# A change to a kernel

A Trainium2 kernel in Tile. Each change is traced through the code before it is run; then its result is given, and at the end why.

## The inputs

From the reference program:

~~~python
D_MODEL = 1024
BATCH = 1
SEQ = 512
DEPTH = 1
N_META = 16
A_HEADS = 4
A_DK = 64
A_DV = 2 * A_DK
B_HEADS = 4
B_DQ = 128
B_DC = 256
B_DV = 128
IDX_HEADS = 8
IDX_DIM = 64
IDX_TOPK_MAX = 256
REL_BUCKETS = 32
REL_MAX_DIST = 128
N_BIAS_HEADS = A_HEADS + B_HEADS
D_FF = 2816
Q_BLOCK = 128
EPS = 1e-6
A_SCALE = A_DK ** -0.5
B_SCALE = B_DC ** -0.5
IN_SIZES = (
    A_HEADS * 2 * A_DK,
    A_HEADS * 2 * A_DK,
    A_HEADS * A_DV,
    B_HEADS * B_DQ,
    B_DC,
    IDX_HEADS * IDX_DIM,
    IDX_DIM,
    IDX_HEADS,
)
N_IN = sum(IN_SIZES)
IN_SPLITS = [int(v) for v in np.cumsum(IN_SIZES)[:-1]]
D_MIX = A_HEADS * A_DV + B_HEADS * B_DV
kernel_name = 'hymba_diffattn_dsa_macaron'
_drawn_inputs = setup_inputs
def setup_inputs(seed: int = 0) -> dict:
    key = jax.random.key(seed)
    ks = jax.random.split(key, 32)
    f32 = jnp.float32
    def nrm(k, shape, scale):
        return jax.random.normal(k, shape, f32) * scale
    def gain(k, shape):
        return 1.0 + 0.02 * jax.random.normal(k, shape, f32)
    L = DEPTH
    return {
        'x': nrm(ks[0], (BATCH, SEQ, D_MODEL), 1.0),
        'meta_tokens': nrm(ks[1], (N_META, D_MODEL), 1.0),
        'rel_bias': nrm(ks[2], (REL_BUCKETS, N_BIAS_HEADS), 0.1),
        'ffn1_norm': gain(ks[3], (L, D_MODEL)),
        'ffn1_w_gate': nrm(ks[4], (L, D_MODEL, D_FF), D_MODEL ** -0.5),
        'ffn1_w_up': nrm(ks[5], (L, D_MODEL, D_FF), D_MODEL ** -0.5),
        'ffn1_w_down': nrm(ks[6], (L, D_FF, D_MODEL), D_FF ** -0.5),
        'mix_norm': gain(ks[7], (L, D_MODEL)),
        'w_in': nrm(ks[8], (L, D_MODEL, N_IN), D_MODEL ** -0.5),
        'a_q_norm': gain(ks[9], (L, A_DK)),
        'a_k_norm': gain(ks[10], (L, A_DK)),
        'a_lambda_q1': nrm(ks[11], (L, A_DK), 0.1),
        'a_lambda_k1': nrm(ks[12], (L, A_DK), 0.1),
        'a_lambda_q2': nrm(ks[13], (L, A_DK), 0.1),
        'a_lambda_k2': nrm(ks[14], (L, A_DK), 0.1),
        'a_subln': gain(ks[15], (L, A_DV)),
        'b_kv_norm': gain(ks[16], (L, B_DC)),
        'b_w_uk': nrm(ks[17], (L, B_HEADS, B_DQ, B_DC), B_DQ ** -0.5),
        'b_q_norm': gain(ks[18], (L, B_DC)),
        'b_w_uv': nrm(ks[19], (L, B_HEADS, B_DC, B_DV), B_DC ** -0.5),
        'w_out': nrm(ks[20], (L, D_MIX, D_MODEL), D_MIX ** -0.5),
        'ffn2_norm': gain(ks[21], (L, D_MODEL)),
        'ffn2_w_gate': nrm(ks[22], (L, D_MODEL, D_FF), D_MODEL ** -0.5),
        'ffn2_w_up': nrm(ks[23], (L, D_MODEL, D_FF), D_MODEL ** -0.5),
        'ffn2_w_down': nrm(ks[24], (L, D_FF, D_MODEL), D_FF ** -0.5),
    }
def setup_inputs(seed=0):
    import zlib
    import numpy as np
    out = dict(_drawn_inputs(seed))
    spreads = {}
    factors = {'ffn1_norm': 4.708,
     'mix_norm': 2.72,
     'a_q_norm': 5.233,
     'a_k_norm': 5.195,
     'a_lambda_k2': 3.114,
     'a_subln': 36.935,
     'b_kv_norm': 8.0,
     'b_q_norm': 8.0,
     'ffn2_norm': 22.063,
     'rel_bias': 5.934,
     'a_lambda_k1': 2.895}
    for name, (base, spread) in spreads.items():
        noise = np.random.default_rng([zlib.crc32(name.encode()), seed]).standard_normal(out[name].shape)
        drawn = base * np.exp(spread * noise) if base else spread * noise
        out[name] = __import__('jax').numpy.asarray(drawn.astype(out[name].dtype))
    for name, factor in factors.items():
        out[name] = (out[name] * factor).astype(out[name].dtype)
    return out
~~~

## The kernel

This version passes the check below. Parts that the changes do not touch are left out, as marked.

~~~python
import math
from contextlib import ExitStack
import numpy as np
import concourse.bass as bass
import concourse.tile as tile
from concourse import mybir
from concourse.act_sets import SETS
from concourse.masks import make_identity
from concourse._compat import with_exitstack
F32 = mybir.dt.float32
F32R = mybir.dt.float32r
AF = mybir.ActivationFunctionType
OP = mybir.AluOpType
AX = mybir.AxisListType
P = 128
D = 1024
KC = D // P
DFF = 2816
NF = DFF // P
SEQ = 512
META = 16
T = SEQ + META
NQ = SEQ // P
A_H = 4
DK = 64
B_H = 4
DC = 256
I_H = 8
I_D = 64
TOPK = min(256, SEQ // 4)
EPS = 1e-6
BIG = 1e30
BUCKETS = 32
MAX_DIST = 128
ETAB = T + P
LOG_EXP = [i for i, x in enumerate(SETS) if x.name == "natural_log_exp_and_others"][0]
LAM_INIT = 0.8 - 0.6 * math.exp(-0.3 * 0)
WSLOT = 4 * 264
MARK = lambda label: None
O_QA, O_KA, O_VA, O_QB, O_CKV, O_IQ, O_IK, O_IW = 0, 512, 1024, 1536, 2048, 2304, 2816, 2880
G_F1, G_MIX, G_F2, G_SUB, G_BQ, G_AQ, G_AK, G_N = 0, 8, 16, 24, 25, 27, 28, 29
def f32(ap):
    return ap.bitcast(F32)
def kts(t):
    return META + P * (t + 1)
class Weights:
    def __init__(self, nc, pool, blocks):
        self.nc, self.pool, self.blocks = nc, pool, blocks
        self.raw, self.parts = {}, {}
        self.low = nc.vector
        self.limit = len(blocks)
        self.nload = self.nconv = self.nget = 0
    def load(self):
        i = self.nload
        if i >= min(len(self.blocks), self.limit):
            return
        self.nload += 1
        b = self.blocks[i]
        t = self.pool.tile([P, WSLOT], F32, tag="raw", bufs=3, name=f"wr{i}")
        self.nc.sync.dma_start(t[:, : b.shape[1]], b)
        self.raw[i] = t
    def conv(self, low=None):
        i = self.nconv
        if i >= len(self.blocks):
            return
        while self.nload <= i:
            self.load()
        self.nconv += 1
        n = self.blocks[i].shape[1]
        r = self.raw.pop(i)
        hi = self.pool.tile([P, WSLOT], F32R, tag="whi", bufs=2, name=f"wh{i}")
        lo = self.pool.tile([P, WSLOT], F32R, tag="wlo", bufs=2, name=f"wl{i}")
        self.nc.scalar.activation(hi[:, :n], r[:, :n], AF.Copy)
        (low or self.low).tensor_sub(lo[:, :n], r[:, :n], f32(hi[:, :n]))
        self.parts[i] = (hi, lo)
        self.load()
    def get(self, ahead=True):
        i = self.nget
        self.nget += 1
        while self.nconv <= i:
            self.conv()
        if ahead:
            while self.nconv <= i + 1 and self.nconv < len(self.blocks):
                self.conv()
        return self.parts.pop(i)
@with_exitstack
def layer(ctx: ExitStack, tc: tile.TileContext, xT, gcols, kvg, lamv, rel, onehot,
          w1g, w1u, w1d, w2g, w2u, w2d, win_t, win_n, win_c, uk, uv, wo, out, dbg=None):
    nc = tc.nc
    PE, V, A, G = nc.tensor, nc.vector, nc.scalar, nc.gpsimd
    ctx.enter_context(tc.manual_schedule())
    pool = ctx.enter_context(tc.tile_pool(name="sb", bufs=1))
    wpool = ctx.enter_context(tc.tile_pool(name="wts", bufs=1))
    small = ctx.enter_context(tc.tile_pool(name="small", bufs=4))
    pp = ctx.enter_context(tc.tile_pool(name="ps", bufs=1, space=bass.MemoryType.PSUM))
    dram = ctx.enter_context(tc.tile_pool(name="dram", bufs=1, space=bass.MemoryType.DRAM))
    def pa(name):
        return pp.tile([P, 2, 512], F32, tag="pa", bufs=3, name=name)
    def pb(name):
        return pp.tile([P, 512], F32, tag="pb", bufs=2, name=name)
    def dump(name, ap):
        if dbg and name in dbg:
            nc.sync.dma_start(dbg[name], ap)
    h = pool.tile([P, KC, T], F32, name="h")
    hg = pool.tile([P, 2 * KC * T], F32R, name="hg")
    hgh = hg[:, : KC * T].rearrange("p (c t) -> p c t", c=KC)
    hgl = hg[:, KC * T:].rearrange("p (c t) -> p c t", c=KC)
    AR = pool.tile([P, 2 * NF * T + 32], F32R, name="AR")
    FA = pool.tile([P, 6624], F32, name="FA")
    R = pool.tile([P, T], F32, name="R")
    sqr = pool.tile([P, 2, T], F32R, name="sqr")
    Rn = pool.tile([P, 5], F32, name="Rn")
    score_off = [0, 144, 144 + 272, 144 + 272 + 400]
    scores = [FA[:, score_off[t]: score_off[t] + kts(t)] for t in range(NQ)]
    sqs, vv = FA[:, 0:T], FA[:, T: 2 * T]
    TT = [FA[:, 1344 + i * T: 1344 + (i + 1) * T] for i in range(2)]
    tmp = [FA[:, 2400 + i * T: 2400 + (i + 1) * T] for i in range(6)]
    TB = [FA[:, 5568 + i * T: 5568 + (i + 1) * T] for i in range(2)]
    blocks = []
# ... lines 120 to 128 left out
    blocks += [uk, uv]
    n_before_wo = len(blocks)
    blocks += [wo[m] for m in range(KC)]
    for wg, wu, wd in ((w2g, w2u, w2d),):
        for f in range(NF):
            blocks += [wg[f], wu[f]]
        for m in range(KC):
            blocks += [wd[m][:, 0:1024], wd[m][:, 1024:2048], wd[m][:, 2048:2816]]
    ws = Weights(nc, wpool, blocks)
    gc = pool.tile([P, G_N], F32, name="gc")
    nc.sync.dma_start(gc, gcols)
    ws.load()
    for m in range(KC):
        nc.scalar.dma_start(h[:, m, :], xT[:, m, :])
    ws.load()
    ident = pool.tile([P, P], F32, name="ident")
    make_identity(nc, ident)
    onesr = pool.tile([P, P], F32R, name="onesr")
    epst = pool.tile([P, 1], F32, name="epst")
    G.memset(epst, EPS)
    onef = TT[0]
    V.memset(onef[:, :P], 1.0)
    V.tensor_copy(onesr, onef[:, :P])
    def rsqrt_start(o, ss, n):
        A.activation(o, ss, AF.Ln, scale=1.0 / n, bias=epst)
        A.activation(o, o, AF.Exp, scale=-0.5)
    def rsqrt_refine(o, ss, n, w):
        V.scalar_tensor_tensor(w, ss, n * EPS, o, op0=OP.add, op1=OP.mult)
        V.scalar_tensor_tensor(w, w, -0.5 / n, o, op0=OP.mult, op1=OP.mult)
        V.scalar_tensor_tensor(o, w, 1.5, o, op0=OP.add, op1=OP.mult)
    def rsqrt_small(ss, n):
        shp = [P, ss.shape[1]]
        y = small.tile(shp, F32, tag=f"ry{shp[1]}", bufs=2, name="ry")
        w = small.tile(shp, F32, tag=f"rw{shp[1]}", bufs=2, name="rw")
        rsqrt_start(y, ss, n)
        rsqrt_refine(y, ss, n, w)
        return y
    def log_exp_tables():
        A.add_instruction(mybir.InstLoadActFuncSet(
            act_func_set_id=LOG_EXP, name=nc.get_next_instruction_name(),
            engine=mybir.EngineType.Activation, ins=[], outs=[]))
    def halves(ap, n):
        return ap.rearrange("p (a b) -> p a b", a=2) if n > 512 else ap
    def split_h(m, goff, c0):
        g = gc[:, goff + m: goff + m + 1]
        A.activation(hgh[:, m, c0:], h[:, m, c0:], AF.Copy, scale=g)
        V.scalar_tensor_tensor(hgl[:, m, c0:], h[:, m, c0:], g, f32(hgh[:, m, c0:]),
                               op0=OP.mult, op1=OP.subtract)
        if m == 0:
            A.activation(sqs[:, c0:], h[:, m, c0:], AF.Square)
        else:
            t = TT[m % 2]
            A.activation(t[:, c0:], h[:, m, c0:], AF.Square)
            G.tensor_add(sqs[:, c0:], sqs[:, c0:], t[:, c0:])
    def rms_total(goff, c0):
        A.activation(sqr[:, 0, c0:], sqs[:, c0:], AF.Copy)
        V.tensor_sub(sqr[:, 1, c0:], sqs[:, c0:], f32(sqr[:, 0, c0:]))
        n = T - c0
        ps = pa("rms")
        if goff != G_F1:
            log_exp_tables()
        if n > 512:
            for i in range(2):
                for k in range(2):
                    PE.matmul(ps[:, i, : T // 2], onesr, sqr[:, k, i * (T // 2): (i + 1) * (T // 2)],
                              start=(k == 0), stop=(k == 1))
            src = ps[:, :, : T // 2]
        else:
            for k in range(2):
                PE.matmul(ps[:, 0, :n], onesr, sqr[:, k, c0:], start=(k == 0), stop=(k == 1))
            src = ps[:, 0, :n]
        Rv = halves(R[:, c0:], n)
        rsqrt_start(Rv, src, D)
        rsqrt_refine(Rv, src, D, halves(TT[0][:, c0:], n))
    kvgt = pool.tile([P, DC], F32, name="kvgt")
    lam = pool.tile([P, 1], F32, name="lam")
    gk = pool.tile([P, 1], F32, name="gk")
    gb = pool.tile([P, 2], F32, name="gb")
    gs = pool.tile([P, 1], F32, name="gs")
    dtab = dram.tile([I_H + 1, ETAB], F32, name="dtab")
    drep = dram.tile([I_H + 1, P, ETAB], F32, name="drep")
    oh = FA[:, 5568: 5568 + ETAB]
    rb = small.tile([BUCKETS + 1, I_H + 1], F32, tag="rb", bufs=1, name="rb")
# ... lines 212 to 216 left out
    G.dma_start(kvgt, bass.AP(tensor=kvg.tensor, offset=kvg.offset, ap=[[0, P], [1, DC]]))
    G.dma_start(lt, bass.AP(tensor=lamv.tensor, offset=lamv.offset, ap=[[0, P], [DK, 4], [1, DK]]))
    def mixer_constants():
        lsum = small.tile([P, 2], F32, tag="lsum", bufs=1, name="lsum")
        V.tensor_mul(lt[:, 0:2, :], lt[:, 0:2, :], lt[:, 2:4, :])
        V.reduce_sum(lsum, lt[:, 0:2, :], axis=AX.X)
        lexp = small.tile([P, 2], F32, tag="lexp", bufs=1, name="lexp")
# ... lines 224 to 229 left out
    def bias_table():
# ... lines 231 to 238 left out
        G.dma_start(drep, bass.AP(tensor=dtab.tensor, offset=dtab.offset,
                                  ap=[[ETAB, I_H + 1], [0, P], [1, ETAB]]))
    def load_bias(dst, hd):
        G.dma_start(dst, bass.AP(tensor=drep.tensor, offset=drep.offset + hd * P * ETAB + P - 1,
                                 ap=[[ETAB - 1, P], [1, T]]))
    def bias_win(tt, t):
        return tt[:, P * (NQ - 1 - t): T]
    log_exp_tables()
# ... lines 247 to 250 left out
    def ffn(goff_next, c0, after_first, post_extra):
        n = T - c0
        gh, gl = AR[:, : NF * T], AR[:, NF * T: 2 * NF * T]
        gh = gh.rearrange("p (c t) -> p c t", c=NF)
        gl = gl.rearrange("p (c t) -> p c t", c=NF)
        cols = [(0, T // 2), (T // 2, T)] if n > 512 else [(c0, T)]
        def pv(ps):
            return ps[:, :, : T // 2] if n > 512 else ps[:, 0, :n]
        def mm(ps, wh, wl, nk, xh, xl, k0, ktot):
            wh = wh[:, : nk * P].rearrange("p (k m) -> p k m", k=nk)
            wl = wl[:, : nk * P].rearrange("p (k m) -> p k m", k=nk)
            for k in range(nk):
                kk = k0 + k
                for p_, (w, x) in enumerate(((wh, xh), (wh, xl), (wl, xh))):
                    for i, (a, b) in enumerate(cols):
                        PE.matmul(ps[:, i, : b - a], w[:, k, :], x[:, kk, a:b],
                                  start=(kk == 0 and p_ == 0), stop=(kk == ktot - 1 and p_ == 2))
        for f in range(NF):
            pg = pa(f"g{f}")
            mm(pg, *ws.get(), KC, hgh, hgl, 0, KC)
            if f == 0:
                after_first()
            if f == 3 and goff_next is not None:
                bias_table()
            pu = pa(f"u{f}")
            mm(pu, *ws.get(), KC, hgh, hgl, 0, KC)
            b3 = (f % 2) * 3
            t, s, u = (halves(tmp[b3 + i][:, :n], n) for i in range(3))
            Rv = halves(R[:, c0:], n)
            V.tensor_mul(t, pv(pg), Rv)
            A.activation(s, t, AF.Silu)
            V.tensor_mul(u, pv(pu), Rv)
            V.tensor_mul(u, s, u)
            uf = tmp[b3 + 2][:, :n]
            A.activation(gh[:, f, c0:], uf, AF.Copy)
            V.tensor_sub(gl[:, f, c0:], uf, f32(gh[:, f, c0:]))
        MARK("down")
        for m in range(KC):
            pd = pa(f"d{m}")
            for k0, nk in ((0, 8), (8, 8), (16, 6)):
                mm(pd, *ws.get(), nk, gh, gl, k0, NF)
            hm = halves(h[:, m, c0:], n)
            V.scalar_tensor_tensor(hm, pv(pd), 0.5, hm, op0=OP.mult, op1=OP.add)
            post_extra(m)
    hsave = dram.tile([P, KC, SEQ], F32, name="hsave")
    def post1(m):
        split_h(m, G_MIX, 0)
        nc.sync.dma_start(hsave[:, m, :], h[:, m, META:])
    MARK("ffn1")
    ffn(G_MIX, 0, lambda: rms_total(G_F1, 0), post1)
    for m in range(KC):
        dump(f"h1_{m}", h[:, m, :])
    qb = [AR[:, i * 1024: (i + 1) * 1024] for i in range(4)]
    qbh, qbl = [q[:, :512] for q in qb], [q[:, 512:] for q in qb]
    iqh, iql = qbh, qbl
    SL = 4096
    slot = [AR[:, SL + i * 2080: SL + (i + 1) * 2080] for i in range(4)]
    kh, kl = [s[:, 0:T] for s in slot], [s[:, T: 2 * T] for s in slot]
    qh, ql = [s[:, 1056: 1568] for s in slot], [s[:, 1568: 2080] for s in slot]
    ikh, ikl = slot[3][:, 0:T], slot[3][:, T: 2 * T]
    qlh = [s[:, 0:1024].rearrange("p (c t) -> p c t", c=2) for s in slot]
    qll = [s[:, 1024:2048].rearrange("p (c t) -> p c t", c=2) for s in slot]
    VA = SL + 4 * 2080
    vah = AR[:, VA: VA + 2560].rearrange("p (j d) -> p j d", j=5)
    val = AR[:, VA + 2560: VA + 5120].rearrange("p (j d) -> p j d", j=5)
    CN = VA + 5120
    cnh = AR[:, CN: CN + 1280].rearrange("p (j d) -> p j d", j=5)
    cnl = AR[:, CN + 1280: CN + 2560].rearrange("p (j d) -> p j d", j=5)
    cth = AR[:, CN + 2560: CN + 3616].rearrange("p (c t) -> p c t", c=2)
    ctl = AR[:, CN + 3616: CN + 4672].rearrange("p (c t) -> p c t", c=2)
    oh_, ol_ = [None] * 8, [None] * 8
    for i in range(4):
        oh_[i], ol_[i] = qbh[i], qbl[i]
        oh_[4 + i], ol_[4 + i] = slot[i][:, 0:512], slot[i][:, 512:1024]
    aTh = [hg[:, i * 4096: i * 4096 + 2048].rearrange("p (c t) -> p c t", c=4) for i in range(2)]
    aTl = [hg[:, i * 4096 + 2048: i * 4096 + 4096].rearrange("p (c t) -> p c t", c=4) for i in range(2)]
    def tok(j):
        return (0, P) if j == 0 else (META + P * (j - 1), META + P * j)
    pe_q, dve_q = [], []
    credit = [0.0]
    def fill(npe, us):
        for _ in range(npe):
            if pe_q:
                pe_q.pop(0)()
        credit[0] = min(credit[0] + us, 4.0) if dve_q else 0.0
        while dve_q and credit[0] > 0:
            cost, f = dve_q.pop(0)
            credit[0] -= cost
            f()
    def proj_t(ps, full):
        wh, wl = ws.get()
        wh = wh[:, :1024].rearrange("p (k m) -> p k m", k=KC)
        wl = wl[:, :1024].rearrange("p (k m) -> p k m", k=KC)
        cols = [(0, T // 2), (T // 2, T)] if full else [(META, T)]
        for k in range(KC):
            for p_, (w, x) in enumerate(((wh, hgh), (wh, hgl), (wl, hgh))):
                for i, (a, b) in enumerate(cols):
                    o = ps[:, i, : b - a] if full else ps[:, : b - a]
                    PE.matmul(o, w[:, k, :], x[:, k, a:b], start=(k == 0 and p_ == 0),
                              stop=(k == KC - 1 and p_ == 2))
    def split_ps(hi, lo, src):
        A.activation(hi, src, AF.Copy)
        V.tensor_sub(lo, src, f32(hi))
    MARK("iq/ik")
    ws.low = G
    ws.limit = n_before_wo
# ... lines 357 to 377 left out
    wq = pool.tile([P, NQ, I_H], F32, name="wq")
    cau = TT[1]
    load_bias(cau, I_H)
    load_bias(TT[0], 0)
    def natural(tiles, n, evac, nfill, mid=None):
        wn = [None, None]
        pts = {}
        for s in range(2):
            wh, wl = ws.get()
            wh = wh[:, : 4 * n].rearrange("p (k m) -> p k m", k=4)
            wl = wl[:, : 4 * n].rearrange("p (k m) -> p k m", k=4)
            if s == 1 and mid is not None:
                mid()
            for x, j in enumerate(tiles):
                if s == 0 and x % 2 == 0:
                    pts[x // 2] = pa("nat")
                ps = pts[x // 2][:, x % 2, :n]
                a, b = tok(j)
                for k in range(4):
                    kk = s * 4 + k
                    for p_, (w, xx) in enumerate(((wh, hgh), (wh, hgl), (wl, hgh))):
                        PE.matmul(ps, xx[:, kk, a:b], w[:, k, :], start=(kk == 0 and p_ == 0),
                                  stop=(kk == KC - 1 and p_ == 2))
                if s == 1:
                    evac(x, j, ps)
                fill(*nfill)
    def dots_unit(t, hd):
        c, b = hd // 2, 64 * (hd % 2)
        K = kts(t)
# ... lines 407 to 424 left out
    def topk_round(t):
        m8 = small.tile([P, 8], F32, tag="m8", name="m8")
        V.max(m8, scores[t])
        V.match_replace(scores[t], m8, scores[t], -3e38)
    def topk_mask(t):
        V.tensor_scalar(scores[t], scores[t], -2e38, BIG, op0=OP.is_gt, op1=OP.mult)
    css = small.tile([P, 5], F32, tag="css", bufs=1, name="css")
    craw = FA[:, 2400 + 2 * T: 2400 + 2 * T + 5 * DC].rearrange("p (j d) -> p j d", j=5)
    def ckv_evac(x, j, ps):
        rn = Rn[:, j: j + 1]
        if j > 0:
            V.tensor_scalar(wq[:, j - 1, :], ps[:, DC: DC + I_H], rn, rn, op0=OP.mult, op1=OP.mult)
            V.tensor_scalar_mul(wq[:, j - 1, :], wq[:, j - 1, :], I_H ** -0.5)
        A.activation(craw[:, j, :], ps[:, :DC], AF.Copy, scale=rn)
        sq = tmp[5][:, 0:DC]
        A.activation(sq, craw[:, j, :], AF.Square, accum_out=css[:, j: j + 1])
# ... lines 441 to 443 left out
        for hd in range(I_H):
            pe_q.append(lambda t=t, hd=hd: dots_unit(t, hd))
    def ckv_norm():
        rc = rsqrt_small(css, DC)
        for j in range(5):
            V.scalar_tensor_tensor(craw[:, j, :], craw[:, j, :], rc[:, j: j + 1], kvgt,
                                   op0=OP.mult, op1=OP.mult)
        A.activation(cnh, craw, AF.Copy)
        V.tensor_sub(cnl, craw, f32(cnh))
    def ckv_finish():
        for c in range(2):
            transposes(lambda j, nr: craw[:nr, j, c * P: (c + 1) * P], cth[:, c, :], ctl[:, c, :], None)
    def transposes(src, dh, dl, gain, tiles=(0, 1, 2, 3, 4)):
# ... lines 457 to 473 left out
    kss = small.tile([P, 20], F32, tag="kss", bufs=1, name="kss")
    def head_evac(x, j, ps):
        rn = Rn[:, j: j + 1]
        A.activation(kraw[:, x, :], ps, AF.Copy, scale=rn)
        sq = tmp[5][:, 0:DC]
        A.activation(sq, ps, AF.Square, scale=rn)
        V.reduce_sum(kss[:, 4 * x: 4 * x + 4], sq.rearrange("p (g d) -> p g d", g=4), axis=AX.X)
    def heads_norm(nt):
        rk = rsqrt_small(kss[:, : 4 * nt], DK)
        kv_ = kraw[:, :nt, :].rearrange("p j (g d) -> p (j g) d", g=4)
        V.tensor_mul(kv_, kv_, rk[:, :, None].to_broadcast([P, 4 * nt, DK]))
    def heads_finish(g, nt, dh, dl, gain):
        off = 0 if nt == 5 else 1
        for i in range(2):
            hd = 2 * g + i
            transposes(lambda j, nr: kraw[:nr, j - off, i * P: (i + 1) * P], dh[hd], dl[hd], gain,
                       (0, 1, 2, 3, 4) if nt == 5 else (1, 2, 3, 4))
    def va_evac(g):
        def f(x, j, ps):
            rn = Rn[:, j: j + 1]
            o = vah[:, j, g * DC: (g + 1) * DC]
            A.activation(o, ps, AF.Copy, scale=rn)
            V.scalar_tensor_tensor(val[:, j, g * DC: (g + 1) * DC], ps, rn, f32(o),
                                   op0=OP.mult, op1=OP.subtract)
# ... lines 498 to 503 left out
    MARK("ka")
    natural(all5, DC, head_evac, (1, 0.9))
    heads_norm(5)
    natural(all5, DC, head_evac, (1, 0.9), lambda: heads_finish(0, 5, kh, kl, gk))
    while pe_q:
        fill(1, 0)
    heads_norm(5)
    MARK("qa")
    natural(q4, DC, head_evac, (1, 0.9), lambda: heads_finish(1, 5, kh, kl, gk))
    heads_norm(4)
    natural(q4, DC, head_evac, (1, 0.9), lambda: heads_finish(0, 4, qh, ql, None))
    heads_norm(4)
    MARK("qb")
    for c in range(4):
        ps = pb(f"qb{c}")
        proj_t(ps, False)
        if c == 0:
            heads_finish(1, 4, qh, ql, None)
        split_ps(qbh[c], qbl[c], ps)
        fill(0, 4.0)
    MARK("att")
    ukh, ukl = ws.get(ahead=False)
    uvh, uvl = ws.get(ahead=False)
    ukh, ukl = (w[:, :1024].rearrange("p (h c) -> p h c", h=B_H) for w in (ukh, ukl))
    uvh, uvl = (w[:, :1024].rearrange("p (h c d) -> p h c d", h=B_H, c=2) for w in (uvh, uvl))
    xr = [wpool.tile([P, WSLOT], F32R, tag="raw", bufs=3, name=f"xr{i}") for i in range(3)]
    olh, oll = (x[:, :1024].rearrange("p (c t) -> p c t", c=2) for x in xr[1:])
    MB = CN + 4672
    aM = [(xr[0][:META, 0:512], xr[0][:META, 512:1024]), (AR[:META, MB: MB + 512], AR[:META, MB + 512: MB + 1024])]
    aMh, aMl = [m[0] for m in aM], [m[1] for m in aM]
    units = []
    for hd in ((0, 0), (0, 1), (1, 0), (0, 2), (1, 1), (0, 3), (1, 2), (1, 3)):
        units += [(hd[0], hd[1], t) for t in range(NQ)]
    st = {}
    sbuf = tmp + [h[:, 5, :], h[:, 6, :]]
    def u_scores(i):
        kind, hd, t = units[i]
        K = kts(t)
        if t == 1 and i + 3 < len(units):
            load_bias(TT[(i // 4 + 1) % 2], units[i + 3][1] + A_H * units[i + 3][0])
        bt = bias_win(TT[(i // 4) % 2], t)
        if kind == 1:
            tb = TB[i % 2][:, :K]
            G.tensor_add(tb, bt, scores[t])
            bt = tb
        big = K > 512
        parts = [(0, K // 2), (K // 2, K)] if big else [(0, K)]
        sm = []
        nm = 2 if kind == 0 else 1
        ps = None
        for m in range(nm):
            if ps is None or big:
                ps = pa(f"s{i}")
            for x, (a, b) in enumerate(parts):
                o = ps[:, x if big else m, : b - a]
                if kind == 0:
                    r0 = 64 * m
                    for p_, (l, r) in enumerate(((qh, kh), (qh, kl), (ql, kh))):
                        PE.matmul(o, l[hd][r0: r0 + 64, t * P: (t + 1) * P], r[hd][r0: r0 + 64, a:b],
                                  start=(p_ == 0), stop=(p_ == 2))
                else:
                    for c in range(2):
                        for p_, (l, r) in enumerate(((qlh, cth), (qlh, ctl), (qll, cth))):
                            PE.matmul(o, l[hd][:, c, t * P: (t + 1) * P], r[:, c, a:b],
                                      start=(c == 0 and p_ == 0), stop=(c == 1 and p_ == 2))
            sv = ps[:, :, : K // 2] if big else ps[:, m, :K]
            s = sbuf[(i % 4) * 2 + m][:, :K]
            mn = small.tile([P, 1], F32, tag=f"mn{m}", name="mn")
            V.tensor_tensor_reduce(out=halves(s, K), in0=sv, in1=halves(bt, K), scale=1.0, scalar=3e38,
                                   op0=OP.add, op1=OP.min, accum_out=mn)
            sm.append((s, mn))
        sums = small.tile([P, 2], F32, tag="sums", name="sums")
        for m, (s, mn) in enumerate(sm):
            A.activation(s, s, AF.Exp, scale=-1.0, bias=mn, accum_out=sums[:, m: m + 1])
        st[i] = (sm, sums)
    def u_norm(i):
        kind, hd, t = units[i]
        sm, sums = st[i]
        nm = len(sm)
        rs = small.tile([P, 2], F32, tag="rs", name="rs")
        V.reciprocal(rs[:, :nm], sums[:, :nm])
        s0 = sm[0][0]
        if kind == 0:
            s1 = sm[1][0]
            c1 = small.tile([P, 1], F32, tag="c1", name="c1")
            V.tensor_mul(c1, rs[:, 1:2], lam)
            G.tensor_scalar_mul(s1, s1, c1)
            V.scalar_tensor_tensor(s0, s0, rs[:, 0:1], s1, op0=OP.mult, op1=OP.subtract)
        else:
            V.tensor_scalar_mul(s0, s0, rs[:, 0:1])
    def u_trans(i):
        kind, hd, t = units[i]
        b = (i // 4) % 2
        s0 = st[i][0][0][0]
        pt = pa(f"t{i}")
        PE.transpose(pt[:META, 1, :P], s0[:, :META], ident)
        for c in range(t + 1):
            PE.transpose(pt[:, 0, c * P: (c + 1) * P], s0[:, META + c * P: META + (c + 1) * P], ident)
        tc_ = slice(t * P, (t + 1) * P)
        A.activation(aMh[b][:, tc_], pt[:META, 1, :P], AF.Copy)
        pc = pt[:, 0, : (t + 1) * P].rearrange("p (c q) -> p c q", c=t + 1)
        A.activation(aTh[b][:, : t + 1, tc_], pc, AF.Copy)
        st[i] = (pt, pc)
    def u_low(i):
        t, b = units[i][2], (i // 4) % 2
        pt, pc = st.pop(i)
        tc_ = slice(t * P, (t + 1) * P)
        V.tensor_sub(aMl[b][:, tc_], pt[:META, 1, :P], f32(aMh[b][:, tc_]))
        V.tensor_sub(aTl[b][:, : t + 1, tc_], pc, f32(aTh[b][:, : t + 1, tc_]))
    def values(o, vh, vl, d0, b):
        seq = []
        for p_ in range(3):
            v, a = ((vh, aMh[b]), (vh, aMl[b]), (vl, aMh[b]))[p_]
            seq.append((o, v[:META, 0, d0: d0 + P], a))
        for c in range(NQ):
            for p_ in range(3):
                v, a = ((vh, aTh[b]), (vh, aTl[b]), (vl, aTh[b]))[p_]
                seq.append((o[:, c * P:], v[:, c + 1, d0: d0 + P], a[:, c, c * P:]))
        for x, (oo, l, r) in enumerate(seq):
            PE.matmul(oo, l, r, start=(x == 0), stop=(x == len(seq) - 1))
    vv_a, vv_b, vv_c = (h[:, i, :SEQ] for i in range(3))
    qlraw = h[:, 3:5, :].rearrange("p a t -> p (a t)")[:, :1024].rearrange("p (t c) -> p t c", t=NQ)
    def head_a(hd, b):
        o = pb("oa")
        values(o, vah, val, hd * P, b)
        A.activation(vv_a, o, AF.Square)
        A.activation(sqr[:, 0, :SEQ], vv_a, AF.Copy)
        G.tensor_sub(sqr[:, 1, :SEQ], vv_a, f32(sqr[:, 0, :SEQ]))
        def mean():
            ms = pb("ms")
            for k in range(2):
                PE.matmul(ms, onesr, sqr[:, k, :SEQ], start=(k == 0), stop=(k == 1))
            rsqrt_start(vv_b, ms, P)
            def finish():
                rsqrt_refine(vv_b, ms, P, vv_c)
                V.scalar_tensor_tensor(vv_b, o, gs, vv_b, op0=OP.mult, op1=OP.mult)
                split_ps(oh_[hd], ol_[hd], vv_b)
                if hd == A_H - 1:
                    reload_h((0, 1, 2, 3, 4, 7))
            return finish
        return mean
    def head_b(hd, b):
        def half(c):
            ol = pb("ol")
            values(ol, cnh, cnl, c * P, b)
            split_ps(olh[:, c, :], oll[:, c, :], ol)
            return (lambda: half(1)) if c == 0 else rest
        def rest():
            o = pb("ob")
            for c in range(2):
                for p_, (l, r) in enumerate(((uvh, olh), (uvh, oll), (uvl, olh))):
                    PE.matmul(o, l[:, hd, c, :], r[:, c, :], start=(c == 0 and p_ == 0),
                              stop=(c == 1 and p_ == 2))
            split_ps(oh_[4 + hd], ol_[4 + hd], o)
        return half(0)
    def reload_h(ms):
        for m in ms:
            nc.sync.dma_start(h[:, m, META:], hsave[:, m, :])
    def q_latent(hd):
        ss = small.tile([P, NQ], F32, tag="qss", name="qss")
        for t in range(NQ):
            if t % 2 == 0:
                pq = pa("ql")
            o = pq[:, t % 2, :DC]
            for p_, (l, r) in enumerate(((qbh, ukh), (qbh, ukl), (qbl, ukh))):
                PE.matmul(o, l[hd][:, t * P: (t + 1) * P], r[:, hd, :], start=(p_ == 0), stop=(p_ == 2))
            A.activation(qlraw[:, t, :], o, AF.Copy, scale=Rn[:, t + 1: t + 2])
            A.activation(vv_c[:, :DC], qlraw[:, t, :], AF.Square, accum_out=ss[:, t: t + 1])
        def norm():
            rq = rsqrt_small(ss, DC)
            for t in range(NQ):
                G.tensor_scalar_mul(qlraw[:, t, :], qlraw[:, t, :], rq[:, t: t + 1])
            def finish():
                pt = pa("qt")
                for c in range(2):
                    for t in range(NQ):
                        PE.transpose(pt[:, c, t * P: (t + 1) * P], qlraw[:, t, c * P: (c + 1) * P], ident)
                for c in range(2):
                    g = gb[:, c: c + 1]
                    A.activation(qlh[hd][:, c, :], pt[:, c, :], AF.Copy, scale=g)
                    V.scalar_tensor_tensor(qll[hd][:, c, :], pt[:, c, :], g, f32(qlh[hd][:, c, :]),
                                           op0=OP.mult, op1=OP.subtract)
            return finish
        return norm
    n = len(units)
    pending = []
    for i in range(n + 8):
        now, pending = pending, []
        tr = 0 <= i - 3 < n
        if tr:
            u_trans(i - 3)
        if 0 <= i - 2 < n:
            u_norm(i - 2)
        if i < n:
            u_scores(i)
        if tr:
            u_low(i - 3)
        pending = [r for r in [f() for f in now] if r is not None]
        if tr and units[i - 3][2] == NQ - 1:
            kind, hd, t = units[i - 3]
            pending.append(lambda f=(head_a, head_b)[kind], hd=hd, b=((i - 3) // 4) % 2: f(hd, b))
        if i < n and units[i][0] == 0 and units[i][2] == NQ - 1:
            pending.append(q_latent(units[i][1]))
        if i == n - 1:
            ws.limit = len(blocks)
            ws.conv()
        if i < 8:
            fill(0, 4.0)
    assert not pending
    reload_h((5, 6))
    MARK("wo")
    for m in range(KC):
        ps = pb(f"wo{m}")
        wh, wl = ws.get()
        wh = wh[:, :1024].rearrange("p (k m) -> p k m", k=KC)
        wl = wl[:, :1024].rearrange("p (k m) -> p k m", k=KC)
        for k in range(KC):
            for p_, (w, x) in enumerate(((wh, oh_), (wh, ol_), (wl, oh_))):
                PE.matmul(ps, w[:, k, :], x[k], start=(k == 0 and p_ == 0), stop=(k == KC - 1 and p_ == 2))
        V.tensor_add(h[:, m, META:], ps, h[:, m, META:])
        dump(f"h2_{m}", h[:, m, META:])
        split_h(m, G_F2, META)
    def store(m):
        nc.sync.dma_start(out[m], h[:, m, META:])
    MARK("ffn2")
    ws.low = V
    ffn(None, META, lambda: rms_total(G_F2, META), store)
def _bucket_onehot():
    e = np.arange(ETAB)
# ... lines 733 to 740 left out
def _lhs_blocks(w):
    k, n = w.shape
    return np.ascontiguousarray(w.reshape(k // P, P, n // P, P).transpose(2, 1, 0, 3).reshape(n // P, P, k))
def _rhs_halves(w):
    n = w.shape[1]
    return w.reshape(2, 4, P, n).transpose(0, 2, 1, 3).reshape(2, P, 4 * n)
def arrays_of(inputs):
# ... lines 748 to 751 left out
    cols = [a["ffn1_norm"][0].reshape(KC, P).T, a["mix_norm"][0].reshape(KC, P).T,
            a["ffn2_norm"][0].reshape(KC, P).T, a["a_subln"][0][:, None],
            a["b_q_norm"][0].reshape(2, P).T, np.tile(a["a_q_norm"][0], 2)[:, None],
            np.tile(a["a_k_norm"][0], 2)[:, None]]
# ... lines 756 to 776 left out
_INS = ["xT", "gcols", "kvg", "lamv", "rel", "onehot", "w1g", "w1u", "w1d", "w2g", "w2u", "w2d",
        "win_t", "win_n", "win_c", "uk", "uv", "wo"]
def kernel(**inputs):
# ... lines 780 to 783 left out
    args = [nc.dram_tensor(n, arrays[n].shape, mybir.dt.from_np(arrays[n].dtype), kind="ExternalInput").ap()
            for n in _INS]
    out = nc.dram_tensor("out_0_dram", (KC, P, SEQ), F32, kind="ExternalOutput").ap()
# ... lines 787 to 792 left out
~~~

## The check

Each version is built for the chip and then run in the instruction-level simulator with its race detector on. The run must end, and the outputs must be finite and agree with the reference within bounds. A version can fail by a data race, a semaphore race, a deadlock, NaN or inf, wrong values, a read of memory that it has not written, or a refusal by the build. The simulator fills memory that was never written with NaN and refuses most reads of bytes that still belong to an earlier tile. Tile gives a tile its slot at its first write; tiles of one tag take their slots in the order in which the code first writes them, while other ready work may be reordered; a deadlock over slots is found when the kernel is built.

## Change 1, to the kernel above

~~~diff
--- before.py
+++ after.py
@@ -101,7 +101,8 @@
     def dump(name, ap):
         if dbg and name in dbg:
             nc.sync.dma_start(dbg[name], ap)
-    h = pool.tile([P, KC, T], F32, name="h")
+    h0 = pool.tile([P, KC, T], F32, tag="h", name="h0")
+    res = [h0]
     hg = pool.tile([P, 2 * KC * T], F32R, name="hg")
     hgh = hg[:, : KC * T].rearrange("p (c t) -> p c t", c=KC)
     hgl = hg[:, KC * T:].rearrange("p (c t) -> p c t", c=KC)
@@ -139,7 +140,7 @@
     nc.sync.dma_start(gc, gcols)
     ws.load()
     for m in range(KC):
-        nc.scalar.dma_start(h[:, m, :], xT[:, m, :])
+        nc.scalar.dma_start(h0[:, m, :], xT[:, m, :])
     ws.load()
     ident = pool.tile([P, P], F32, name="ident")
     make_identity(nc, ident)
@@ -170,7 +171,7 @@
     def halves(ap, n):
         return ap.rearrange("p (a b) -> p a b", a=2) if n > 512 else ap
     def split_h(m, goff, c0):
-        g = gc[:, goff + m: goff + m + 1]
+        g, h = gc[:, goff + m: goff + m + 1], res[0]
         A.activation(hgh[:, m, c0:], h[:, m, c0:], AF.Copy, scale=g)
         V.scalar_tensor_tensor(hgl[:, m, c0:], h[:, m, c0:], g, f32(hgh[:, m, c0:]),
                                op0=OP.mult, op1=OP.subtract)
@@ -289,17 +290,17 @@
             pd = pa(f"d{m}")
             for k0, nk in ((0, 8), (8, 8), (16, 6)):
                 mm(pd, *ws.get(), nk, gh, gl, k0, NF)
-            hm = halves(h[:, m, c0:], n)
+            hm = halves(res[0][:, m, c0:], n)
             V.scalar_tensor_tensor(hm, pv(pd), 0.5, hm, op0=OP.mult, op1=OP.add)
             post_extra(m)
     hsave = dram.tile([P, KC, SEQ], F32, name="hsave")
     def post1(m):
         split_h(m, G_MIX, 0)
-        nc.sync.dma_start(hsave[:, m, :], h[:, m, META:])
+        nc.sync.dma_start(hsave[:, m, :], h0[:, m, META:])
     MARK("ffn1")
     ffn(G_MIX, 0, lambda: rms_total(G_F1, 0), post1)
     for m in range(KC):
-        dump(f"h1_{m}", h[:, m, :])
+        dump(f"h1_{m}", h0[:, m, :])
     qb = [AR[:, i * 1024: (i + 1) * 1024] for i in range(4)]
     qbh, qbl = [q[:, :512] for q in qb], [q[:, 512:] for q in qb]
     iqh, iql = qbh, qbl
@@ -322,8 +323,6 @@
     for i in range(4):
         oh_[i], ol_[i] = qbh[i], qbl[i]
         oh_[4 + i], ol_[4 + i] = slot[i][:, 0:512], slot[i][:, 512:1024]
-    aTh = [hg[:, i * 4096: i * 4096 + 2048].rearrange("p (c t) -> p c t", c=4) for i in range(2)]
-    aTl = [hg[:, i * 4096 + 2048: i * 4096 + 4096].rearrange("p (c t) -> p c t", c=4) for i in range(2)]
     def tok(j):
         return (0, P) if j == 0 else (META + P * (j - 1), META + P * j)
     pe_q, dve_q = [], []
@@ -514,44 +513,43 @@
     natural(q4, DC, head_evac, (1, 0.9), lambda: heads_finish(0, 4, qh, ql, None))
     heads_norm(4)
     MARK("qb")
-    for c in range(4):
+    def q_b(c):
         ps = pb(f"qb{c}")
         proj_t(ps, False)
-        if c == 0:
-            heads_finish(1, 4, qh, ql, None)
         split_ps(qbh[c], qbl[c], ps)
-        fill(0, 4.0)
+    q_b(0)
+    heads_finish(1, 4, qh, ql, None)
     MARK("att")
-    ukh, ukl = ws.get(ahead=False)
-    uvh, uvl = ws.get(ahead=False)
-    ukh, ukl = (w[:, :1024].rearrange("p (h c) -> p h c", h=B_H) for w in (ukh, ukl))
-    uvh, uvl = (w[:, :1024].rearrange("p (h c d) -> p h c d", h=B_H, c=2) for w in (uvh, uvl))
-    xr = [wpool.tile([P, WSLOT], F32R, tag="raw", bufs=3, name=f"xr{i}") for i in range(3)]
-    olh, oll = (x[:, :1024].rearrange("p (c t) -> p c t", c=2) for x in xr[1:])
+    h2 = pool.tile([P, KC * T], F32R, tag="h", name="h2")
+    aTh, aTl = [[x[:, i * 2048: (i + 1) * 2048].rearrange("p (c t) -> p c t", c=4) for x in (h2, hg)]
+                for i in range(2)]
     MB = CN + 4672
-    aM = [(xr[0][:META, 0:512], xr[0][:META, 512:1024]), (AR[:META, MB: MB + 512], AR[:META, MB + 512: MB + 1024])]
-    aMh, aMl = [m[0] for m in aM], [m[1] for m in aM]
+    aMh = [AR[:META, MB: MB + 512], hg[:META, 4096:4608]]
+    aMl = [AR[:META, MB + 512: MB + 1024], hg[:META, 4608:5120]]
+    olh, oll = (hg[:, 5120 + i * 1024: 6144 + i * 1024].rearrange("p (c t) -> p c t", c=2) for i in range(2))
+    chain = pa("chain")
+    uku, uvu, buf = [], [], {}
     units = []
-    for hd in ((0, 0), (0, 1), (1, 0), (0, 2), (1, 1), (0, 3), (1, 2), (1, 3)):
-        units += [(hd[0], hd[1], t) for t in range(NQ)]
+    for kind, hd in ((0, 0), (0, 1), (0, 2), (1, 0), (0, 3), (1, 1), (1, 2), (1, 3)):
+        units += [(kind, hd, t) for t in range(NQ)]
+    n = len(units)
     st = {}
-    sbuf = tmp + [h[:, 5, :], h[:, 6, :]]
+    def bias_of(i):
+        return bias_win(TT[(i // 4) % 2], units[i][2])
+    def u_mask(i):
+        kind, hd, t = units[i]
+        if kind == 1:
+            G.tensor_add(TB[i % 2][:, : kts(t)], bias_of(i), scores[t])
     def u_scores(i):
         kind, hd, t = units[i]
         K = kts(t)
-        if t == 1 and i + 3 < len(units):
-            load_bias(TT[(i // 4 + 1) % 2], units[i + 3][1] + A_H * units[i + 3][0])
-        bt = bias_win(TT[(i // 4) % 2], t)
-        if kind == 1:
-            tb = TB[i % 2][:, :K]
-            G.tensor_add(tb, bt, scores[t])
-            bt = tb
+        if t == 2 and i + 2 < n:
+            load_bias(TT[(i // 4 + 1) % 2], units[i + 2][1] + A_H * units[i + 2][0])
         big = K > 512
         parts = [(0, K // 2), (K // 2, K)] if big else [(0, K)]
-        sm = []
-        nm = 2 if kind == 0 else 1
+        views = []
         ps = None
-        for m in range(nm):
+        for m in range(2 if kind == 0 else 1):
             if ps is None or big:
                 ps = pa(f"s{i}")
             for x, (a, b) in enumerate(parts):
@@ -566,8 +564,15 @@
                         for p_, (l, r) in enumerate(((qlh, cth), (qlh, ctl), (qll, cth))):
                             PE.matmul(o, l[hd][:, c, t * P: (t + 1) * P], r[:, c, a:b],
                                       start=(c == 0 and p_ == 0), stop=(c == 1 and p_ == 2))
-            sv = ps[:, :, : K // 2] if big else ps[:, m, :K]
-            s = sbuf[(i % 4) * 2 + m][:, :K]
+            views.append(ps[:, :, : K // 2] if big else ps[:, m, :K])
+        st[i] = views
+    def u_soft(i):
+        kind, hd, t = units[i]
+        K = kts(t)
+        bt = bias_of(i) if kind == 0 else TB[i % 2][:, :K]
+        sm = []
+        for m, sv in enumerate(st[i]):
+            s = tmp[(i % 3) * 2 + m][:, :K]
             mn = small.tile([P, 1], F32, tag=f"mn{m}", name="mn")
             V.tensor_tensor_reduce(out=halves(s, K), in0=sv, in1=halves(bt, K), scale=1.0, scalar=3e38,
                                    op0=OP.add, op1=OP.min, accum_out=mn)
@@ -577,7 +582,7 @@
             A.activation(s, s, AF.Exp, scale=-1.0, bias=mn, accum_out=sums[:, m: m + 1])
         st[i] = (sm, sums)
     def u_norm(i):
-        kind, hd, t = units[i]
+        kind = units[i][0]
         sm, sums = st[i]
         nm = len(sm)
         rs = small.tile([P, 2], F32, tag="rs", name="rs")
@@ -585,132 +590,168 @@
         s0 = sm[0][0]
         if kind == 0:
             s1 = sm[1][0]
-            c1 = small.tile([P, 1], F32, tag="c1", name="c1")
-            V.tensor_mul(c1, rs[:, 1:2], lam)
-            G.tensor_scalar_mul(s1, s1, c1)
+            V.tensor_scalar(s1, s1, rs[:, 1:2], lam, op0=OP.mult, op1=OP.mult)
             V.scalar_tensor_tensor(s0, s0, rs[:, 0:1], s1, op0=OP.mult, op1=OP.subtract)
         else:
             V.tensor_scalar_mul(s0, s0, rs[:, 0:1])
     def u_trans(i):
-        kind, hd, t = units[i]
-        b = (i // 4) % 2
+        t, b = units[i][2], (i // 4) % 2
         s0 = st[i][0][0][0]
-        pt = pa(f"t{i}")
-        PE.transpose(pt[:META, 1, :P], s0[:, :META], ident)
+        pt = pb(f"t{i}")
         for c in range(t + 1):
-            PE.transpose(pt[:, 0, c * P: (c + 1) * P], s0[:, META + c * P: META + (c + 1) * P], ident)
-        tc_ = slice(t * P, (t + 1) * P)
-        A.activation(aMh[b][:, tc_], pt[:META, 1, :P], AF.Copy)
-        pc = pt[:, 0, : (t + 1) * P].rearrange("p (c q) -> p c q", c=t + 1)
-        A.activation(aTh[b][:, : t + 1, tc_], pc, AF.Copy)
-        st[i] = (pt, pc)
+            PE.transpose(pt[:, c * P: (c + 1) * P], s0[:, META + c * P: META + (c + 1) * P], ident)
+        pm = pt[:META, (t + 1) * P: (t + 2) * P] if t < NQ - 1 else pb(f"tm{i}")[:META, :P]
+        PE.transpose(pm, s0[:, :META], ident)
+        pc = pt[:, : (t + 1) * P].rearrange("p (c q) -> p c q", c=t + 1)
+        st[i] = (pc, pm)
+    def u_high(i):
+        t, b = units[i][2], (i // 4) % 2
+        pc, pm = st[i]
+        q = slice(t * P, (t + 1) * P)
+        A.activation(aTh[b][:, : t + 1, q], pc, AF.Copy)
+        A.activation(aMh[b][:, q], pm, AF.Copy)
     def u_low(i):
         t, b = units[i][2], (i // 4) % 2
-        pt, pc = st.pop(i)
-        tc_ = slice(t * P, (t + 1) * P)
-        V.tensor_sub(aMl[b][:, tc_], pt[:META, 1, :P], f32(aMh[b][:, tc_]))
-        V.tensor_sub(aTl[b][:, : t + 1, tc_], pc, f32(aTh[b][:, : t + 1, tc_]))
+        pc, pm = st.pop(i)
+        q = slice(t * P, (t + 1) * P)
+        V.tensor_sub(aTl[b][:, : t + 1, q], pc, f32(aTh[b][:, : t + 1, q]))
+        V.tensor_sub(aMl[b][:, q], pm, f32(aMh[b][:, q]))
     def values(o, vh, vl, d0, b):
         seq = []
-        for p_ in range(3):
-            v, a = ((vh, aMh[b]), (vh, aMl[b]), (vl, aMh[b]))[p_]
+        for v, a in ((vh, aMh[b]), (vh, aMl[b]), (vl, aMh[b])):
             seq.append((o, v[:META, 0, d0: d0 + P], a))
         for c in range(NQ):
-            for p_ in range(3):
-                v, a = ((vh, aTh[b]), (vh, aTl[b]), (vl, aTh[b]))[p_]
+            for v, a in ((vh, aTh[b]), (vh, aTl[b]), (vl, aTh[b])):
                 seq.append((o[:, c * P:], v[:, c + 1, d0: d0 + P], a[:, c, c * P:]))
         for x, (oo, l, r) in enumerate(seq):
             PE.matmul(oo, l, r, start=(x == 0), stop=(x == len(seq) - 1))
-    vv_a, vv_b, vv_c = (h[:, i, :SEQ] for i in range(3))
-    qlraw = h[:, 3:5, :].rearrange("p a t -> p (a t)")[:, :1024].rearrange("p (t c) -> p t c", t=NQ)
     def head_a(hd, b):
-        o = pb("oa")
+        o, ms = chain[:, 0, :], chain[:, 1, :]
+        sq, y = buf["vv"][:, :SEQ], R[:, :SEQ]
         values(o, vah, val, hd * P, b)
-        A.activation(vv_a, o, AF.Square)
-        A.activation(sqr[:, 0, :SEQ], vv_a, AF.Copy)
-        G.tensor_sub(sqr[:, 1, :SEQ], vv_a, f32(sqr[:, 0, :SEQ]))
-        def mean():
-            ms = pb("ms")
-            for k in range(2):
-                PE.matmul(ms, onesr, sqr[:, k, :SEQ], start=(k == 0), stop=(k == 1))
-            rsqrt_start(vv_b, ms, P)
-            def finish():
-                rsqrt_refine(vv_b, ms, P, vv_c)
-                V.scalar_tensor_tensor(vv_b, o, gs, vv_b, op0=OP.mult, op1=OP.mult)
-                split_ps(oh_[hd], ol_[hd], vv_b)
-                if hd == A_H - 1:
-                    reload_h((0, 1, 2, 3, 4, 7))
-            return finish
-        return mean
+        yield
+        A.activation(sq, o, AF.Square)
+        A.activation(sqr[:, 0, :SEQ], sq, AF.Copy)
+        G.tensor_sub(sqr[:, 1, :SEQ], sq, f32(sqr[:, 0, :SEQ]))
+        yield
+        for k in range(2):
+            PE.matmul(ms, onesr, sqr[:, k, :SEQ], start=(k == 0), stop=(k == 1))
+        yield
+        rsqrt_start(y, ms, P)
+        yield
+        yield
+        rsqrt_refine(y, ms, P, sq)
+        V.scalar_tensor_tensor(y, o, gs, y, op0=OP.mult, op1=OP.mult)
+        yield
+        yield
+        A.activation(oh_[hd], y, AF.Copy)
+        yield
+        yield
+        V.tensor_sub(ol_[hd], y, f32(oh_[hd]))
+        yield
     def head_b(hd, b):
-        def half(c):
-            ol = pb("ol")
+        for c in range(2):
+            ol = chain[:, c, :]
             values(ol, cnh, cnl, c * P, b)
-            split_ps(olh[:, c, :], oll[:, c, :], ol)
-            return (lambda: half(1)) if c == 0 else rest
-        def rest():
-            o = pb("ob")
-            for c in range(2):
-                for p_, (l, r) in enumerate(((uvh, olh), (uvh, oll), (uvl, olh))):
-                    PE.matmul(o, l[:, hd, c, :], r[:, c, :], start=(c == 0 and p_ == 0),
-                              stop=(c == 1 and p_ == 2))
-            split_ps(oh_[4 + hd], ol_[4 + hd], o)
-        return half(0)
-    def reload_h(ms):
-        for m in ms:
-            nc.sync.dma_start(h[:, m, META:], hsave[:, m, :])
+            yield
+            if c == 1:
+                V.tensor_sub(oll[:, 0, :], chain[:, 0, :], f32(olh[:, 0, :]))
+            A.activation(olh[:, c, :], ol, AF.Copy)
+            yield
+        yield
+        V.tensor_sub(oll[:, 1, :], chain[:, 1, :], f32(olh[:, 1, :]))
+        yield
+        o = chain[:, 0, :]
+        uvh, uvl = uvu
+        for c in range(2):
+            for p_, (l, r) in enumerate(((uvh, olh), (uvh, oll), (uvl, olh))):
+                PE.matmul(o, l[:, hd, c, :], r[:, c, :], start=(c == 0 and p_ == 0),
+                          stop=(c == 1 and p_ == 2))
+        yield
+        A.activation(oh_[4 + hd], o, AF.Copy)
+        V.tensor_sub(ol_[4 + hd], o, f32(oh_[4 + hd]))
+        yield
     def q_latent(hd):
+        ukh, ukl = uku
+        qlraw = buf["ql"][:, :1024].rearrange("p (t c) -> p t c", t=NQ)
         ss = small.tile([P, NQ], F32, tag="qss", name="qss")
+        pq = pa("ql").rearrange("p a (b c) -> p (a b) c", b=2)
         for t in range(NQ):
-            if t % 2 == 0:
-                pq = pa("ql")
-            o = pq[:, t % 2, :DC]
             for p_, (l, r) in enumerate(((qbh, ukh), (qbh, ukl), (qbl, ukh))):
-                PE.matmul(o, l[hd][:, t * P: (t + 1) * P], r[:, hd, :], start=(p_ == 0), stop=(p_ == 2))
-            A.activation(qlraw[:, t, :], o, AF.Copy, scale=Rn[:, t + 1: t + 2])
-            A.activation(vv_c[:, :DC], qlraw[:, t, :], AF.Square, accum_out=ss[:, t: t + 1])
-        def norm():
-            rq = rsqrt_small(ss, DC)
+                PE.matmul(pq[:, t, :], l[hd][:, t * P: (t + 1) * P], r[:, hd, :],
+                          start=(p_ == 0), stop=(p_ == 2))
+        for t in range(NQ):
+            A.activation(qlraw[:, t, :], pq[:, t, :], AF.Copy, scale=Rn[:, t + 1: t + 2])
+        yield
+        for t in range(NQ):
+            A.activation(buf["sq"][:, :DC], qlraw[:, t, :], AF.Square, accum_out=ss[:, t: t + 1])
+        y = small.tile([P, NQ], F32, tag="rqy", bufs=2, name="rqy")
+        w = small.tile([P, NQ], F32, tag="rqw", bufs=2, name="rqw")
+        rsqrt_start(y, ss, DC)
+        yield
+        rsqrt_refine(y, ss, DC, w)
+        for t in range(NQ):
+            V.tensor_scalar_mul(qlraw[:, t, :], qlraw[:, t, :], y[:, t: t + 1])
+        yield
+        for c in range(2):
+            pt = pa("qt")
             for t in range(NQ):
-                G.tensor_scalar_mul(qlraw[:, t, :], qlraw[:, t, :], rq[:, t: t + 1])
-            def finish():
-                pt = pa("qt")
-                for c in range(2):
-                    for t in range(NQ):
-                        PE.transpose(pt[:, c, t * P: (t + 1) * P], qlraw[:, t, c * P: (c + 1) * P], ident)
-                for c in range(2):
-                    g = gb[:, c: c + 1]
-                    A.activation(qlh[hd][:, c, :], pt[:, c, :], AF.Copy, scale=g)
-                    V.scalar_tensor_tensor(qll[hd][:, c, :], pt[:, c, :], g, f32(qlh[hd][:, c, :]),
-                                           op0=OP.mult, op1=OP.subtract)
-            return finish
-        return norm
-    n = len(units)
-    pending = []
-    for i in range(n + 8):
-        now, pending = pending, []
-        tr = 0 <= i - 3 < n
+                PE.transpose(pt[:, 0, t * P: (t + 1) * P], qlraw[:, t, c * P: (c + 1) * P], ident)
+            g = gb[:, c: c + 1]
+            A.activation(qlh[hd][:, c, :], pt[:, 0, :], AF.Copy, scale=g)
+            V.scalar_tensor_tensor(qll[hd][:, c, :], pt[:, 0, :], g, f32(qlh[hd][:, c, :]),
+                                   op0=OP.mult, op1=OP.subtract)
+            if c == 0:
+                yield
+    chains, qchains = [], []
+    def advance(gs_):
+        for g in list(gs_):
+            if next(g, 1) == 1:
+                gs_.remove(g)
+    i = 0
+    u_scores(0)
+    while i < n or chains or st:
+        tr = 0 <= i - 2 < n
+        if 0 <= i - 1 < n:
+            u_norm(i - 1)
+        advance(qchains)
+        advance(chains)
         if tr:
-            u_trans(i - 3)
-        if 0 <= i - 2 < n:
-            u_norm(i - 2)
+            u_trans(i - 2)
         if i < n:
-            u_scores(i)
+            u_soft(i)
         if tr:
-            u_low(i - 3)
-        pending = [r for r in [f() for f in now] if r is not None]
-        if tr and units[i - 3][2] == NQ - 1:
-            kind, hd, t = units[i - 3]
-            pending.append(lambda f=(head_a, head_b)[kind], hd=hd, b=((i - 3) // 4) % 2: f(hd, b))
+            u_high(i - 2)
+        advance(chains)
+        if tr:
+            u_low(i - 2)
+        if i + 1 < n:
+            u_mask(i + 1)
+            u_scores(i + 1)
+        if tr and units[i - 2][2] == NQ - 1:
+            kind, hd, t = units[i - 2]
+            chains.append((head_a, head_b)[kind](hd, ((i - 2) // 4) % 2))
         if i < n and units[i][0] == 0 and units[i][2] == NQ - 1:
-            pending.append(q_latent(units[i][1]))
+            if i == NQ - 1:
+                for x, w in ((uku, ws.get(ahead=False)), (uvu, ws.get(ahead=False))):
+                    x += list(w)
+                uku[:] = [w[:, :1024].rearrange("p (h c) -> p h c", h=B_H) for w in uku]
+                uvu[:] = [w[:, :1024].rearrange("p (h c d) -> p h c d", h=B_H, c=2) for w in uvu]
+                for x in ("ql", "vv", "sq"):
+                    buf[x] = wpool.tile([P, WSLOT], F32, tag="raw", bufs=3, name=f"buf_{x}")
+            qchains.append(q_latent(units[i][1]))
+        if i < B_H - 1:
+            q_b(i + 1)
         if i == n - 1:
             ws.limit = len(blocks)
             ws.conv()
         if i < 8:
             fill(0, 4.0)
-    assert not pending
-    reload_h((5, 6))
+        i += 1
+    h3 = pool.tile([P, KC, T], F32, tag="h", name="h3")
+    res[0] = h3
+    for m in range(KC):
+        nc.sync.dma_start(h3[:, m, META:], hsave[:, m, :])
     MARK("wo")
     for m in range(KC):
         ps = pb(f"wo{m}")
@@ -720,11 +761,10 @@
         for k in range(KC):
             for p_, (w, x) in enumerate(((wh, oh_), (wh, ol_), (wl, oh_))):
                 PE.matmul(ps, w[:, k, :], x[k], start=(k == 0 and p_ == 0), stop=(k == KC - 1 and p_ == 2))
-        V.tensor_add(h[:, m, META:], ps, h[:, m, META:])
-        dump(f"h2_{m}", h[:, m, META:])
+        V.tensor_add(h3[:, m, META:], ps, h3[:, m, META:])
         split_h(m, G_F2, META)
     def store(m):
-        nc.sync.dma_start(out[m], h[:, m, META:])
+        nc.sync.dma_start(out[m], h3[:, m, META:])
     MARK("ffn2")
     ws.low = V
     ffn(None, META, lambda: rms_total(G_F2, META), store)
~~~

### Trace

**Step 1. The hunks in order.**
- `h` becomes `h0`, `h2`, `h3` under pool tag `h` (one slot); `res[0]` selects the tile for `split_h` and `ffn`.
- `aTh`/`aTl` move to `h2` (b=0) and `hg` (b=1). `aMh`/`aMl` use AR at MB and hg 4096:5120. `olh`/`oll` use hg 5120:7168.
- `q_b` runs c=0 early and c=1..3 in iterations 0..2.
- `chain = pa("chain")` is one PSUM tile of tag `pa` (3 slots of two banks), used by every head.
- The unit order changes. `u_scores` is split into `u_mask`, `u_scores` and `u_soft`; scratch is `tmp` modulo 3.
- `u_trans` moves to `pb` (2 slots of one bank); `u_high` is split off.
- `head_a`, `head_b` and `q_latent` become generators. `q_latent` still takes `pa` tiles.
- Raw slots hold `buf` ql, vv and sq. `h3` is reloaded from `hsave`.

**Step 2. Tag `h`.** Is `h0` still read after `h2` is written? Its last printed readers are `post1`'s copy to `hsave`, `split_h` and `dump`, all issued earlier. The first write of `h2` is `u_high(0)` in iteration 2. `h3` is first written by the reload, after the loop, when all `values` calls are issued. `res[0] = h3` precedes the later `split_h`. Only columns META: are loaded and read, since `c0` is META there. This closes.

**Step 3. Sizes.** AR has 2·22·528+32 = 23264 columns. CN = 4096+8320+5120 = 17536, so MB = 22208 and MB+1024 = 23232, which fits. hg has 8448 columns and the last use ends at 7168. `h2` has 4224 and 4096 are used. Everything is in bounds.

**Step 4. hg against `q_b`.** `q_b(1..3)` reads `hgh`/`hgl` in iterations 0, 1 and 2. The first write into hg is `u_high(4)`, since b = (4//4)%2 = 1, in iteration 6. Tile tracks that reuse inside one tile, and the order is right.

**Step 5. Bias windows and scratch.** `u_scores(2)` is issued in iteration 1 and loads TT[1] for unit 4. `u_scores(6)`, in iteration 5, reloads TT[0], last read by `u_soft(3)` in iteration 3. For `tmp`, unit 7 uses tmp[2] and tmp[3], as unit 4 did; `u_trans(4)` read them in iteration 6. Both close. In `u_norm`, `V.tensor_scalar(s1, s1, rs[:, 1:2], lam, ...)` takes two fp32 [P,1] scalars of one dtype, which the Trainium skill's Vector engine page allows.

**Step 6. `pb` slots.** For t=3, `u_trans` takes `t{i}` and `tm{i}`, both slots. They are released by `u_low(i)` in the same iteration. `q_b(3)` comes at the end of iteration 2, after `u_low(0)`. Between `u_trans` and `u_low` the calls of `advance(chains)` take no `pb` tile. This holds.

**Step 7. Weight slots.** `q_b(3)` gets its block and converts uk ahead. In iteration 3 uk and uv are taken; the third `whi` user is `ws.conv()` at i=31, by which time uk's last reader, `q_latent(3)` in iteration 20, has been issued. `buf` readers have been issued by iteration 31 too. No cycle shows there.

**Step 8. `pa` slots before `chain` is live.** Does the permanent `chain` leave enough? Units are A0 = 0..3 and A1 = 4..7. `q_latent(0)` is appended at the end of iteration 3, so its first advance is in iteration 4.
- Iteration 4: `s4` holds one slot and `ql` a second. The copies out of `pq` are issued in that advance.
- Iteration 5: the second advance does the squares and `rsqrt_start`, with no `pa`. At its end `head_a(0)` is appended, because `units[3][2]` is 3.
- Iteration 6: the third advance does the refinement, with no `pa`. Then `advance(chains)` runs `values(o, ...)`, the first write of `chain`. `s6` also holds a slot until `u_soft(6)`.

`chain` now keeps its slot until the last head, since every head reads and writes that one tile.

**Step 9. End of iteration 6.** `u_scores(7)` is issued: kind 0, t=3, K = 16+128·4 = 528, so `big` is true. The line `if ps is None or big:` runs `ps = pa(f"s{i}")` for m=0 and again for m=1. Both tiles are kept in `views`, and their only reader is `u_soft(7)`. Three slots are held: `chain`, `s7` for m=0 and `s7` for m=1. The former code read each score tile at once, inside its own m trip.

**Step 10. Iteration 7.** The order is `u_norm(6)`, `advance(qchains)`, `advance(chains)`, and only later `u_soft(7)`. The fourth advance of `q_latent(0)` follows its third yield: `pt = pa("qt")`, then four `PE.transpose` into it. This needs a fourth slot out of three.

Which instruction can free one? `chain` has uses in all later heads. Each `s7` tile is released after its `V.tensor_tensor_reduce` in `u_soft(7)`. On the Vector queue, before that reduce in code order, stands `V.scalar_tensor_tensor(qll[hd][:, c, :], pt[:, 0, :], ...)`, which reads the transposes' result. The circle is: the transposes wait for a slot, the slot waits for the reduce, the reduce stands behind the `qll` write, and that write waits for the transposes. The Trainium skill's PSUM page calls the Vector queue strict FIFO, so once issued in this order nothing overtakes.

**Step 11. Could reordering open it?** The reduce of unit 7 needs only the scores, TT[1] and free `tmp` columns, so it is ready on data. A scheduler free to hoist it above the `qll` write would break the circle. But the kernel enters `tc.manual_schedule()`, which by its name keeps the written order. This is the one doubt.

**Step 12. Other trips.** In iteration 11 the same pattern recurs for `q_latent(1)`, with `u_scores(11)` holding two tiles. In iteration 8 `qt` for c=1 meets `s8` and `chain`, which is exactly three; `ql` of the next chain follows the reads of that `qt`, so that trip closes. Iteration 7 is the first place.

**Step 13. Head chains overlapping.** `head_a` needs ten advances, two per iteration: iterations 6 to 10. In iteration 10 the next head writes chain[0] and `sq`, while the old one only reads `y` and `oh_`. R is rewritten later. The values stay right.

**Step 14. Weighing.** The data paths traced close; the slot cycle of steps 9 and 10 is met on every run in written order. The forecast is a deadlock over the `pa` slots, found at the build, with a remaining chance that reordering moves `u_soft(7)` ahead.

Verdict before the run: it deadlocks (chance of passing: 22 in 100).

### Result

The version deadlocked.

~~~text
DeadlockException: Deadlock detected!
Tile qt_6148 (needed by I-6149, InstMatmult from kernel.py::699) is waiting for a slot of tag 'pa' of pool 'ps' (bufs=3); all of that tag's slots are held by chain_5742, s7_6130, s7_6137.
Tile wr93_7167 (needed by I-7168, InstDMACopy from kernel.py::60) is waiting for a slot of tag 'raw' of pool 'wts' (bufs=3); all of that tag's slots are held by buf_ql_6001, buf_sq_6003, buf_vv_6002.
If the tiles on a line above must be live at the same time, raise bufs= for their tag or give some of them another tag.
  line 827, in kernel: with tile.TileContext(nc) as tc:
~~~

## Trying a fix

Steps 9 and 10 found it: qt_6148 waits for a third-of-three `pa` slot behind chain_5742, s7_6130 and s7_6137. The wr93_7167 line is likely a knock-on. A repair must issue `u_soft(i)`, which frees the score tiles, before `advance(qchains)`; this also mends iteration 11.

~~~diff
--- before.py
+++ after.py
@@ -715,5 +715,4 @@
         if 0 <= i - 1 < n:
             u_norm(i - 1)
-        advance(qchains)
         advance(chains)
         if tr:
@@ -721,4 +720,5 @@
         if i < n:
             u_soft(i)
+        advance(qchains)
         if tr:
             u_high(i - 2)
~~~

After `u_soft(i)` only `chain` can still hold a `pa` slot, so `ql` or `qt` fits, and its readers precede `u_scores(i + 1)`. Each `qlh` is still complete before its B units. The `raw` slots then free before `wo`. The remaining risk is a fault the deadlock hid: the change drops four `fill(0, 4.0)` calls, and whether `dve_q` empties before `u_mask(12)` rests on left-out lines. Chance of passing: 82 in 100.

The patched version passed the check.

The pass confirms that freeing the score tiles first breaks the circle, so the patch cures it; it was not run on a chip. "third-of-three" is wrong: `qt` is a fourth tile for three slots. "must" is too strong: reducing each score tile at once would also free its slot in time. The query chain loses its place ahead of `u_soft(i)`. Iteration 11 was not tested alone, and the doubt over `dve_q` rested on left-out lines.

## Why change 1 failed

A new tile of a full tag needs one holder whose remaining uses do not wait, through their data or their place in an in-order queue, for anything that waits for the new tile. The rule comes from Tile's slots and the in-order queues, here the Vector queue in the written order that `tc.manual_schedule()` keeps. Before the change `u_scores` reduced the scores of each m trip within that trip, so no score tile was still needed after the call. The build stops while the instructions are being ordered, so nothing reaches a chip.

The trace in hindsight. The forecast was right, and step 10 decided it on the slot count of steps 8 and 9. One detail of step 5 is false: `u_trans(4)` reads only `s0`, which is tmp[2], while tmp[3] was last read by `u_norm(4)` in iteration 5; the reuse by unit 7 still closes. Step 11 rested on a guess, that `tc.manual_schedule()` "by its name keeps the written order"; the result settles that no reordering moved the reduce of `u_soft(7)` ahead. The recurrence of step 12 at iteration 11 was never reached in the failing order. The trace did not foresee the message's `raw` line; step 7 saw "No cycle" there, and the patched version passed with those slots unchanged, so that line was downstream of the `pa` stop.

To carry over. When a change gives one PSUM tile a long life and issues score matmuls an iteration before their reader, count the tag's slots at the largest unit (two tiles when K exceeds 512 and the unit is of kind 0), and where a new tile goes beyond the slots, check that the reader freeing one of them does not stand behind work that waits for the new tile.
